# A change to a kernel

A Trainium2 kernel in Tile. Each change is traced through the code before it is run; then its result is given, and at the end why.

## The inputs

From the reference program:

~~~python
D_MODEL = 1024
BATCH = 1
SEQ = 128
DEPTH = 2
DEC_BATCH = 1
DEC_SEQ = 256
PAST_LEN = 128
GRID_W = 64
MIX_WIDTH = D_MODEL
A_WIDTH = MIX_WIDTH // 2
A_HEADS = 4
A_V_DIM = A_WIDTH // A_HEADS
A_QK_DIM = A_V_DIM // 2
B_WIDTH = MIX_WIDTH // 4
C_WIDTH = MIX_WIDTH - A_WIDTH - B_WIDTH
C_GROUPS = 4
C_GROUP_DIM = C_WIDTH // C_GROUPS
CHUNK = 128
CONV_W = 3
D_FF = 4 * D_MODEL
Q_BLOCK = 128
ROPE_BASE = 10000.0
ROPE_AXIS_DIM = A_QK_DIM // 2
IN_WIDTH = 3 * A_WIDTH + 3 * B_WIDTH + 2 * C_WIDTH
EPS = 1e-6
kernel_name = 'hybrid_diffattn_conv_chunkmlp_prefix_dit'
_drawn_inputs = setup_inputs
def setup_inputs(seed: int = 0) -> dict:
    key = jax.random.key(seed)
    ks = jax.random.split(key, 24)
    n = lambda k, s, sc: jax.random.normal(k, s, jnp.float32) * sc
    return {
        'x_prompt': n(ks[0], (BATCH, SEQ, D_MODEL), 1.0),
        'x_sample': n(ks[1], (DEC_BATCH, DEC_SEQ, D_MODEL), 1.0),
        'cache_k': n(ks[2], (DEC_BATCH, DEPTH, PAST_LEN, A_HEADS, 2 * A_QK_DIM), 1.0),
        'cache_v': n(ks[3], (DEC_BATCH, DEPTH, PAST_LEN, A_HEADS, A_V_DIM), 1.0),
        'c': n(ks[4], (DEC_BATCH, D_MODEL), 1.0),
        'c_ctx': n(ks[5], (D_MODEL,), 1.0),
        'w_mod': n(ks[6], (DEPTH, D_MODEL, 6 * D_MODEL), 0.5 * D_MODEL ** -0.5),
        'b_mod': n(ks[7], (DEPTH, 6 * D_MODEL), 0.02),
        'norm_mix': 1.0 + n(ks[8], (DEPTH, D_MODEL), 0.02),
        'norm_mlp': 1.0 + n(ks[9], (DEPTH, D_MODEL), 0.02),
        'w_in': n(ks[10], (DEPTH, D_MODEL, IN_WIDTH), D_MODEL ** -0.5),
        'lam_q1': n(ks[11], (DEPTH, A_QK_DIM), 0.1),
        'lam_k1': n(ks[12], (DEPTH, A_QK_DIM), 0.1),
        'lam_q2': n(ks[13], (DEPTH, A_QK_DIM), 0.1),
        'lam_k2': n(ks[14], (DEPTH, A_QK_DIM), 0.1),
        'subln': 1.0 + n(ks[15], (DEPTH, A_V_DIM), 0.02),
        'conv_w': n(ks[16], (DEPTH, CONV_W, B_WIDTH), CONV_W ** -0.5),
        'conv_b': n(ks[17], (DEPTH, B_WIDTH), 0.02),
        'w_s': n(ks[18], (DEPTH, C_GROUPS, CHUNK, CHUNK), CHUNK ** -0.5),
        'b_s': 1.0 + n(ks[19], (DEPTH, C_GROUPS, CHUNK), 0.02),
        'w_out': n(ks[20], (DEPTH, MIX_WIDTH, D_MODEL), MIX_WIDTH ** -0.5),
        'w_up': n(ks[21], (DEPTH, D_MODEL, D_FF), D_MODEL ** -0.5),
        'w_down': n(ks[22], (DEPTH, D_FF, D_MODEL), D_FF ** -0.5),
        'norm_final': 1.0 + n(ks[23], (D_MODEL,), 0.02),
    }
def setup_inputs(seed=0):
    import zlib
    import numpy as np
    out = dict(_drawn_inputs(seed))
    spreads = {}
    factors = {'norm_mix': 2.843,
     'norm_mlp': 4.576,
     'lam_q1': 6.32,
     'lam_k1': 6.1,
     'lam_q2': 7.442,
     'lam_k2': 8.0,
     'subln': 64.0,
     'conv_b': 24.869,
     'b_s': 25.344,
     'norm_final': 8.447,
     'cache_k': 8.0,
     'cache_v': 8.0}
    for name, (base, spread) in spreads.items():
        noise = np.random.default_rng([zlib.crc32(name.encode()), seed]).standard_normal(out[name].shape)
        drawn = base * np.exp(spread * noise) if base else spread * noise
        out[name] = __import__('jax').numpy.asarray(drawn.astype(out[name].dtype))
    for name, factor in factors.items():
        out[name] = (out[name] * factor).astype(out[name].dtype)
    return out
~~~

## The kernel

This version passes the check below. Lines that stand in the diff are not repeated here, as marked.

~~~python
import math
from contextlib import ExitStack
import concourse.bass as bass
import concourse.tile as tile
from concourse import mybir
from concourse._compat import with_exitstack
F32 = mybir.dt.float32
F32R = mybir.dt.float32r
AF = mybir.ActivationFunctionType
ALU = mybir.AluOpType
AX = mybir.AxisListType
P = 128
DM = 1024
KT = DM // P
DEPTH = 2
TP = 128
TS = 256
T = TP + TS
NH = 4
GRID_W = 64
EPS = 1e-6
FT = 4 * DM // P
HALF = FT // 2
GROUPS = ((0, 0, TP), (1, TP, T))
S_BMOD, S_NMIX, S_NMLP, S_SUBLN, S_CW, S_CB = 0, 48, 56, 64, 65, 71
# ... lines 26 to 38 stand in the diff
    work = ctx.enter_context(tc.tile_pool(name="work", bufs=2))
    ps = ctx.enter_context(tc.tile_pool(name="ps", bufs=1, space=bass.MemoryType.PSUM))
# ... lines 41 to 55 stand in the diff
    sct = const.tile([P, KT, 32], F32, name="sct")
    nc.vector.memset(sct, 0.0)
    se = const.tile([P, KT, 2], F32, name="se")
    nc.scalar.activation(se, c_sb, AF.Exp, scale=-1.0)
    nc.vector.tensor_scalar_add(se, se, 1.0)
    nc.vector.reciprocal(se, se)
    nc.vector.tensor_mul(sct[:, :, 0:2], c_sb, se)
    state = {"chunk": 0}
    def raw_chunk(src):
# ... lines 65 to 77 stand in the diff
        return ps.tile([P, 512], F32, tag="acc", name=name, bufs=4)
    def misc_tile(name="misc"):
        return ps.tile([P, 512], F32, tag="misc", name=name, bufs=3)
    def mm3(out, w, a, wsl, asl, first, last):
        (wh, wl), (ah, al) = w, a
        mm(out, wh[wsl], ah[asl], start=first, stop=False)
        mm(out, wh[wsl], al[asl], start=False, stop=False)
        mm(out, wl[wsl], ah[asl], start=False, stop=last)
# ... lines 86 to 132 stand in the diff
        elif dt == 1:
            stat["acc"] = work.tile([P, T], F32, name="sacc", bufs=1)
# ... lines 135 to 152 stand in the diff
        return y
# ... lines 154 to 160 stand in the diff
            )
        for g, a, b in GROUPS:
            nc.scalar.activation(hh[:, dt, a:b], t[:, a:b], AF.Identity, bias=shift[:, dt, g : g + 1])
        for g, a, b in GROUPS:
            nc.vector.scalar_tensor_tensor(
                hl[:, dt, a:b], t[:, a:b], shift[:, dt, g : g + 1], hh[:, dt, a:b].bitcast(F32),
                ALU.add, ALU.subtract,
            )
    def scaled(dt, scale):
        for g, a, b in GROUPS:
            nc.scalar.activation(hh[:, dt, a:b], x[:, dt, a:b], AF.Identity, scale=scale[:, dt, g : g + 1])
        for g, a, b in GROUPS:
            nc.vector.scalar_tensor_tensor(
                hl[:, dt, a:b], x[:, dt, a:b], scale[:, dt, g : g + 1], hh[:, dt, a:b].bitcast(F32),
                ALU.mult, ALU.subtract,
            )
    def shift_columns(shift):
        nc.scalar.copy(hh[:, :, T:TE], shift)
        nc.vector.tensor_sub(hl[:, :, T:TE], shift, hh[:, :, T:TE].bitcast(F32))
    def residual(dt, pacc, gate):
        for g, a, b in GROUPS:
# ... lines 182 to 200 stand in the diff
                for tt in range(T // P):
                    ah = a[0][:, kt, tt * P : tt * P + P]
                    al = a[1][:, kt, tt * P : tt * P + P]
                    o = out[tt][:, 0:width]
                    mm(o, ah, wh[:, cols], start=(kt == 0), stop=False)
                    mm(o, ah, wl[:, cols], start=False, stop=False)
                    mm(o, al, wh[:, cols], start=False, stop=(kt == KT - 1))
        return out
    zp = [const.tile([P, T + 3], F32, name=f"zp{i}") for i in range(2)]
# ... lines 210 to 221 stand in the diff
        nc.vector.reduce_sum(s2, pr, axis=AX.X)
        nc.scalar.activation(s2, s2, AF.Exp)
        nc.vector.tensor_sub(neg_lam[:, d : d + 1], s2[:, 1:2], s2[:, 0:1])
# ... lines 225 to 301 stand in the diff
                )
            nc.vector.reciprocal(s, s)
            nc.vector.tensor_scalar_mul(s[:, 1:2], s[:, 1:2], neg_lam[:, d : d + 1])
            nc.vector.tensor_scalar_mul(e[:, 1, 0:nk], e[:, 1, 0:nk], s[:, 1:2])
            nc.vector.scalar_tensor_tensor(e[:, 0, 0:nk], e[:, 0, 0:nk], s[:, 0:1], e[:, 1, 0:nk], ALU.mult, ALU.add)
            return e
        at_tiles = {}
        def transpose_unit(h, u, e):
            nk = TP if u == 0 else T
            pt = misc_tile("pt")
            for j in range(nk // P):
                nc.tensor.transpose(pt[:, j * P : j * P + P], e[:, 0, j * P : j * P + P], ident)
            if u == 0:
                at_tiles[h] = (
                    work.tile([P, P], F32, name="atp"),
                    work.tile([P, 3, TS], F32, name="ats"),
                )
                nc.scalar.copy(at_tiles[h][0], pt[:, 0:P])
            else:
                nc.scalar.copy(
                    at_tiles[h][1][:, :, (u - 1) * P : u * P], pt[:, 0:T].rearrange("p (j q) -> p j q", j=3)
                )
        def attend_out(h):
            atp, ats = at_tiles[h]
            cols = slice(h * P, h * P + P)
            po = misc_tile("po")
            mm(po[:, 0:TP], v_t[:, 0, cols], atp, start=True, stop=True)
            for j, vv in enumerate((cv_t[:, cols], v_t[:, 1, cols], v_t[:, 2, cols])):
                mm(po[:, TP:T], vv, ats[:, j, :], start=(j == 0), stop=(j == 2))
# ... lines 331 to 344 stand in the diff
            for u in range(3):
                e = attend_unit(h, u)
                transpose_unit(h, u, e)
            attend_out(h)
        def conv(ct):
# ... lines 350 to 355 stand in the diff
                nc.vector.tensor_mul(z[:, s0 + off : s1 + off], px[:, s0:s1], gc[:, s0:s1])
            w = lambda i: sm[:, lay + S_CW + 2 * i + ct : lay + S_CW + 2 * i + ct + 1]
            b = sm[:, lay + S_CB + ct : lay + S_CB + ct + 1]
            cz = work.tile([P, T + 1], F32, name="cz", tag="tB", bufs=2)
# ... lines 360 to 378 stand in the diff
                g = 2 * ct + g2
# ... lines 380 to 418 stand in the diff
            scaled(dt, amlp[d])
            stat_tile(dt)
        order = (4, 5, 0, 1, 2, 6, 7, 3)
        for i0 in range(0, KT, 2):
            wts = [chunk() for _ in range(2)]
# ... lines 424 to 430 stand in the diff
        rstd = None
        for f in range(2):
            ah = wpool.tile([P, HALF, T], F32R, tag="hidH", name="ah")
            al = wpool.tile([P, HALF, T], F32R, tag="hidL", name="al")
# ... lines 435 to 453 stand in the diff
                pt = acc_tile("pdn")
                for c in range(2):
                    w = chunk()
                    for k in range(8):
# ... lines 458 to 475 stand in the diff
    return np.ascontiguousarray(w[:, cols : cols + P].reshape(KT, P, P).transpose(1, 0, 2)).reshape(P, 1024)
def _pack(inp):
    import numpy as np
    A = {k: np.asarray(v) for k, v in inp.items()}
# ... lines 480 to 493 stand in the diff
                chunks.append(_tiles(w, base + ct * P))
        wv = w[:, VS0 : VS0 + 256].reshape(2, 4, P, 256).transpose(0, 2, 1, 3)
        chunks += list(wv.reshape(2, P, 1024))
        for ct in range(2):
            chunks.append(_tiles(w, U0 + ct * P))
        for i in range(KT):
            chunks.append(_tiles(A["w_out"][d], i * P))
        for f in range(2):
            for i in range(HALF):
                chunks.append(_tiles(A["w_up"][d], (f * HALF + i) * P))
            for dt in range(KT):
                for c in range(2):
# ... lines 506 to 532 stand in the diff
                    (tok % GRID_W).astype(np.float32)[None] * inv[:, None]])
    cos, sin = np.cos(ang), np.sin(ang)
    cs = np.stack([cos, cos], 1).reshape(64, TS)
    sn = np.stack([-sin, sin], 1).reshape(64, TS)
    out["rope"] = np.stack([np.tile(cs, (2, 1)), np.tile(sn, (2, 1))], 1).astype(np.float32)
    out["ident"] = np.eye(P, dtype=np.float32)
    return {k: np.ascontiguousarray(v) for k, v in out.items()}
def kernel(**inputs):
    import numpy as np
    import concourse.bacc as bacc
    from concourse.bass_utils import run_bass_kernel_spmd
    packed = _pack(inputs)
    nc = bacc.Bacc("TRN2", target_bir_lowering=False, num_devices=1)
    arrays, args = {}, []
    for name, a in packed.items():
        arrays[f"in_{name}_dram"] = a
        args.append(nc.dram_tensor(f"in_{name}_dram", a.shape, mybir.dt.from_np(a.dtype), kind="ExternalInput").ap())
    for i, (shape, dtype) in enumerate(_OUTS):
        args.append(nc.dram_tensor(f"out_{i}_dram", shape, mybir.dt.from_np(np.dtype(dtype)), kind="ExternalOutput").ap())
    with tile.TileContext(nc) as tc:
        dit_kernel(tc, *args)
    r = run_bass_kernel_spmd(nc, [arrays], core_ids=[0]).results[0]
    y = r["out_0_dram"].reshape(DM, T).T
    y_prompt = np.ascontiguousarray(y[:TP])[None]
    y_sample = np.ascontiguousarray(y[TP:])[None]
    new_k = np.ascontiguousarray(r["out_1_dram"].transpose(0, 3, 1, 2))[None]
    new_v = r["out_2_dram"].reshape(1, DEPTH, TP, NH, P)
    return y_prompt, y_sample, new_k, new_v
~~~

## The check

Each version is built for the chip and then run in the instruction-level simulator with its race detector on. The run must end, and the outputs must be finite and agree with the reference within bounds. A version can fail by a data race, a semaphore race, a deadlock, NaN or inf, wrong values, a read of memory that it has not written, or a refusal by the build. The simulator fills memory that was never written with NaN and refuses most reads of bytes that still belong to an earlier tile. Tile gives a tile its slot at its first write; tiles of one tag take their slots in the order in which the code first writes them, while other ready work may be reordered; a deadlock over slots is found when the kernel is built.

## Change 1, to the kernel above

~~~diff
--- before.py
+++ after.py
@@ -26,13 +26,10 @@
 S_LAYER = 73
 S_FINAL = DEPTH * S_LAYER
 S_ALL = S_FINAL + KT
-B_LAM, B_BS = 0, 256
-B_LAYER = 512
-B_ALL = DEPTH * B_LAYER
 Q0, K0, V0, GB0, GC0, XI0, U0, VS0 = 0, 512, 1024, 1536, 1792, 2048, 2304, 2560
 TE = T + 2
 @with_exitstack
-def dit_kernel(ctx, tc, xT, cT, wmod, wall, ck, cv, ws, small, big, rope, ident_in, yT, kT_out, v_out):
+def dit_kernel(ctx, tc, xT, cT, wmod, wmodT, wall, ck, cv, ws, lam, bs_in, small, rope, ident_in, yT, kT_out, v_out):
     nc = tc.nc
     const = ctx.enter_context(tc.tile_pool(name="const", bufs=1))
     wpool = ctx.enter_context(tc.tile_pool(name="wpool", bufs=1))
@@ -41,15 +38,15 @@
     mm = nc.tensor.matmul
     c_sb = const.tile([P, KT, 2], F32, name="c_sb")
     nc.sync.dma_start(c_sb, cT)
+    ident = const.tile([P, P], F32, name="ident")
+    nc.scalar.dma_start(ident, ident_in)
     x = const.tile([P, KT, T], F32, name="x")
     sm = const.tile([P, S_ALL], F32, name="sm")
-    bg = const.tile([P, B_ALL], F32, name="bg")
+    nc.scalar.dma_start(sm, small)
+    bs = const.tile([P, DEPTH, 2, P], F32, name="bs")
     rp = const.tile([P, 2, TS], F32, name="rp")
-    ident = const.tile([P, P], F32, name="ident")
     ones_d = const.tile([P, P], F32, name="ones_d")
     nc.vector.memset(ones_d, 1.0 / DM)
-    ones_h = const.tile([P, P], F32, name="ones_h")
-    nc.vector.memset(ones_h, 1.0 / P)
     eps_t = const.tile([P, 1], F32, name="eps_t")
     nc.vector.memset(eps_t, EPS)
     nc.scalar.preload_act_table_set("natural_log_exp_and_others")
@@ -65,13 +62,16 @@
         r = wpool.tile([P, 1024], F32, tag="raw", name="raw", bufs=6)
         nc.sync.dma_start(r, src)
         return r
-    def chunk():
+    def chunk(r=None):
         i = state["chunk"]
         state["chunk"] = i + 1
-        r = raw_chunk(wall[i])
-        hi = wpool.tile([P, 1024], F32R, tag="whi", name="whi", bufs=5)
+        if r is None:
+            r = raw_chunk(wall[i])
+        else:
+            nc.sync.dma_start(r, wall[i])
+        hi = wpool.tile([P, 1024], F32R, tag="whi", name="whi", bufs=4)
         nc.scalar.copy(hi, r)
-        lo = wpool.tile([P, 1024], F32R, tag="wlo", name="wlo", bufs=5)
+        lo = wpool.tile([P, 1024], F32R, tag="wlo", name="wlo", bufs=4)
         nc.vector.tensor_sub(lo, r, hi.bitcast(F32))
         return hi, lo
     def acc_tile(name="acc"):
@@ -86,47 +86,70 @@
     modv = [const.tile([P, 6, KT, 2], F32, name=f"modv{d}") for d in range(DEPTH)]
     amix = [const.tile([P, KT, 2], F32, name=f"amix{d}") for d in range(DEPTH)]
     amlp = [const.tile([P, KT, 2], F32, name=f"amlp{d}") for d in range(DEPTH)]
-    def mod_steps():
-        for d in range(DEPTH):
-            for pr in range(3):
-                pm = ps.tile([P, 512], F32, tag="mod", name="pm", bufs=1)
-                for kt in range(KT):
-                    w = [raw_chunk(wmod[d, pr, kt, i]) for i in range(2)]
-                    for j in range(4):
-                        mm(
-                            pm[32 * j : 32 * j + 32, :],
-                            sct[:, kt, :],
-                            w[j // 2][:, 512 * (j % 2) : 512 * (j % 2) + 512],
-                            start=(kt == 0),
-                            stop=(kt == KT - 1),
-                        )
-                    if kt < KT - 1:
-                        yield
-                tr = work.tile([P, 2 * KT, 32], F32, name="tr", bufs=1)
-                nc.vector.transpose(tr.rearrange("p a b -> p (a b)"), pm)
-                mv = modv[d][:, 2 * pr : 2 * pr + 2].rearrange("p a b g -> p (a b) g")
-                base = d * S_LAYER + S_BMOD + pr * 2 * KT
-                nc.vector.tensor_add(
-                    mv, tr[:, :, 0:2], sm[:, base : base + 2 * KT].unsqueeze(2).to_broadcast([P, 2 * KT, 2])
-                )
-                if pr != 1:
-                    o = d * S_LAYER + (S_NMIX if pr == 0 else S_NMLP)
+    def mod_done(d, v, base):
+        o = d * S_LAYER + S_BMOD + v * KT
+        nc.vector.tensor_add(modv[d][:, v], base, sm[:, o : o + KT].unsqueeze(2).to_broadcast([P, KT, 2]))
+        if v in (1, 4):
+            o = d * S_LAYER + (S_NMIX if v == 1 else S_NMLP)
+            nc.vector.scalar_tensor_tensor(
+                (amix if v == 1 else amlp)[d],
+                modv[d][:, v],
+                1.0,
+                sm[:, o : o + KT].unsqueeze(2).to_broadcast([P, KT, 2]),
+                ALU.add,
+                ALU.mult,
+            )
+    def mod_products():
+        for i, (d, v) in enumerate(MOD_PE):
+            pm = ps.tile([P, 256], F32, tag="mod", name="pm", bufs=1)
+            for kt in range(KT):
+                w = raw_chunk(wmod[i, kt])
+                for j in range(4):
+                    mm(
+                        pm[32 * j : 32 * j + 32, :],
+                        sct[:, kt, :],
+                        w[:, 256 * j : 256 * j + 256],
+                        start=(kt == 0),
+                        stop=(kt == KT - 1),
+                    )
+                if kt < KT - 1:
+                    yield
+            tr = work.tile([P, KT, 32], F32, name="tr", tag="rtmp", bufs=1)
+            nc.vector.transpose(tr.rearrange("p a b -> p (a b)"), pm)
+            mod_done(d, v, tr[:, :, 0:2])
+            yield
+    cb = const.tile([P, 2, DM], F32, name="cb")
+    def spread_silu():
+        for g in range(2):
+            for half in range(2):
+                dg = work.tile([P, 4, P], F32, name="dg", tag="e")
+                for i in range(4):
+                    nc.vector.tensor_scalar_mul(dg[:, i], ident, sct[:, 4 * half + i, g : g + 1])
+                pb = acc_tile("pb")
+                mm(pb, ones_d, dg.rearrange("p a b -> p (a b)"), start=True, stop=True)
+                nc.scalar.mul(cb[:, g, 512 * half : 512 * half + 512], pb, float(DM))
+    def mod_sums():
+        for i, (d, v) in enumerate(MOD_DVE):
+            mr = work.tile([P, KT, 2], F32, name="mr", bufs=2)
+            for dt in range(KT):
+                w = raw_chunk(wmodT[i, dt])
+                for g in range(2):
+                    junk = work.tile([P, DM], mybir.dt.bfloat16, name="junk", tag="rope", bufs=1)
                     nc.vector.scalar_tensor_tensor(
-                        (amix if pr == 0 else amlp)[d],
-                        modv[d][:, 1 if pr == 0 else 4],
-                        1.0,
-                        sm[:, o : o + KT].unsqueeze(2).to_broadcast([P, KT, 2]),
-                        ALU.add,
-                        ALU.mult,
+                        junk, w, 1.0, cb[:, g], ALU.mult, ALU.mult, accum_out=mr[:, dt, g : g + 1]
                     )
-                yield
-    mods = mod_steps()
-    def advance(n):
+                if dt < KT - 1:
+                    yield
+            mod_done(d, v, mr)
+            yield
+    products = mod_products()
+    sums = mod_sums()
+    def advance(steps, n=1):
         for _ in range(n):
-            next(mods, None)
+            next(steps, None)
     stat = {}
-    def stat_tile(dt):
-        sq = work.tile([P, T], F32, name="sq", tag="tA", bufs=5)
+    def stat_tile(dt, end=False):
+        sq = work.tile([P, T], F32, name="sq", tag="tA", bufs=4)
         nc.scalar.activation(sq, x[:, dt, :], AF.Square)
         if dt == 0:
             stat["sq0"] = sq
@@ -135,18 +158,21 @@
             nc.vector.scalar_tensor_tensor(stat["acc"], stat["sq0"], 8.0 * EPS, sq, ALU.add, ALU.add)
         elif dt < KT - 1:
             nc.gpsimd.tensor_add(stat["acc"], stat["acc"], sq)
+        elif end:
+            stat["last"] = sq
         else:
-            stat["last"] = sq
+            nc.vector.tensor_add(stat["acc"], stat["acc"], sq)
     def rsqrt_refined(y, a, ms):
         nc.vector.tensor_mul(a, y, y)
         nc.vector.scalar_tensor_tensor(a, a, -0.5, ms, ALU.mult, ALU.mult)
         nc.vector.scalar_tensor_tensor(y, a, 1.5, y, ALU.add, ALU.mult)
-    def rstd_of_x():
+    def rstd_of_x(end=False):
         pm = misc_tile("pstat")
-        mm(pm[:, 0:T], ones_d, stat["acc"], start=True, stop=False)
-        mm(pm[:, 0:T], ones_d, stat["last"], start=False, stop=True)
+        mm(pm[:, 0:T], ones_d, stat["acc"], start=True, stop=not end)
+        if end:
+            mm(pm[:, 0:T], ones_d, stat["last"], start=False, stop=True)
         y = work.tile([P, T], F32, name="rstd", bufs=1)
-        a = work.tile([P, T], F32, name="rtmp", bufs=1)
+        a = work.tile([P, T], F32, name="rtmp", tag="rtmp", bufs=1)
         nc.scalar.activation(y, pm[:, 0:T], AF.Ln)
         nc.scalar.activation(y, y, AF.Exp, scale=-0.5)
         rsqrt_refined(y, a, pm[:, 0:T])
@@ -154,7 +180,7 @@
     hh = const.tile([P, KT, TE], F32R, name="hh")
     hl = const.tile([P, KT, TE], F32R, name="hl")
     def normed(dt, rstd, scale, shift):
-        t = work.tile([P, T], F32, name="t", tag="tA", bufs=5)
+        t = work.tile([P, T], F32, name="t", tag="tA", bufs=4)
         for g, a, b in GROUPS:
             nc.vector.scalar_tensor_tensor(
                 t[:, a:b], x[:, dt, a:b], scale[:, dt, g : g + 1], rstd[:, a:b], ALU.mult, ALU.mult
@@ -182,19 +208,19 @@
             nc.vector.scalar_tensor_tensor(
                 x[:, dt, a:b], pacc[:, a:b], gate[:, dt, g : g + 1], x[:, dt, a:b], ALU.mult, ALU.add
             )
-    def proj_tiles(a, n=1, cols=T, name="acc"):
-        w = [chunk() for _ in range(n)]
+    def proj_tiles(a, n=1, cols=T, name="acc", w=None):
+        w = w or [chunk() for _ in range(n)]
         pt = [acc_tile(name) for _ in range(n)]
         for kt in range(KT):
             for i in range(n):
                 mm3(pt[i][:, 0:cols], w[i], a, (slice(None), slice(kt * P, kt * P + P)),
                     (slice(None), kt, slice(0, cols)), kt == 0, kt == KT - 1)
         return pt
-    def proj_tokens(a, width):
+    def proj_tokens(a, width, ws=()):
         out = [acc_tile("nat") for _ in range(T // P)]
         per = 1024 // width
         for c in range(KT // per):
-            wh, wl = chunk()
+            wh, wl = ws[c] if c < len(ws) else chunk()
             for i in range(per):
                 kt = c * per + i
                 cols = slice(i * width, i * width + width)
@@ -210,12 +236,13 @@
     for z in zp:
         nc.gpsimd.memset(z, 0.0)
     ZSEG = ((0, TP, 1), (TP, T, 2))
+    KSEG = ((0, 0, TP, 0), (1, TP, T, 2 * TP))
     neg_lam = const.tile([P, DEPTH], F32, name="neg_lam")
     subg = const.tile([P, DEPTH], F32, name="subg")
     def lambdas(d):
         li = 0.8 - 0.6 * math.exp(-0.3 * d)
-        o = d * B_LAYER + B_LAM
-        lv = bg[:, o : o + 256].rearrange("p (a b) -> p a b", b=64)
+        lv = work.tile([P, 4, 64], F32, name="lv", tag="e")
+        nc.sync.dma_start(lv, lam[d])
         pr = work.tile([P, 2, 64], F32, name="lpr", bufs=1)
         nc.vector.tensor_mul(pr, lv[:, 0::2, :], lv[:, 1::2, :])
         s2 = work.tile([P, 2], F32, name="ls", bufs=1)
@@ -225,77 +252,115 @@
         nc.vector.tensor_scalar_add(neg_lam[:, d : d + 1], neg_lam[:, d : d + 1], -li)
         s = d * S_LAYER + S_SUBLN
         nc.vector.tensor_scalar_mul(subg[:, d : d + 1], sm[:, s : s + 1], 1.0 - li)
-    advance(4)
-    nc.sync.dma_start(x, xT)
-    nc.sync.dma_start(sm, small)
-    for dt in range(KT):
-        stat_tile(dt)
-    rstd = rstd_of_x()
-    advance(4)
+    def shift_products(raws, shift):
+        sh = const.tile([P, KT, 32], F32, name="sh")
+        nc.vector.memset(sh, 0.0)
+        nc.vector.tensor_copy(sh[:, :, 0:2], shift)
+        sel = const.tile([P, 2], F32, name="sel")
+        nc.vector.reduce_sum(sel, ident.rearrange("p (j g) -> p g j", j=4)[:, 0:2], axis=AX.X)
+        pb = misc_tile("psh")
+        for r in range(2):
+            for j in range(4):
+                kt = 4 * r + j
+                mm(pb[32 * j : 32 * j + 32, :], sh[:, kt, :], raws[:, :, kt * P : kt * P + P], start=(r == 0), stop=(r == 1))
+        sb = work.tile([P, 512], F32, name="shb", tag="e")
+        nc.scalar.copy(sb, pb)
+        po = misc_tile("psb")
+        for i in range(4):
+            mm(po[:, 2 * i : 2 * i + 2], sb[:, i * P : i * P + P], sel, start=True, stop=True)
+        return po
     for d in range(DEPTH):
         lay = d * S_LAYER
         a = (hh, hl)
-        y = wpool.tile([P, 2, KT, T], F32R, tag="hidH", name="y")
-        yh, yl = y[:, 0], y[:, 1]
-        qkv = wpool.tile([P, HALF * T], F32, tag="hidL", name="qkv")
-        q_t = qkv[:, 0:1536].rearrange("p (h t) -> p h t", h=NH)
-        k_t = qkv[:, 1536:3584].rearrange("p (h t) -> p h t", h=NH)
-        v_t = qkv[:, 3584:5120].rearrange("p (n c) -> p n c", n=3)
-        cv_t = qkv[:, 5120:5632]
-        wsT = work.tile([P, NH, P], F32, name="wsT", bufs=1)
-        def small_loads():
-            if d == 0:
-                nc.sync.dma_start(rp, rope)
-                nc.sync.dma_start(ident, ident_in)
-                nc.sync.dma_start(bg, big)
-                for i in range(DEPTH):
-                    lambdas(i)
-            nc.sync.dma_start(k_t[:, :, TP : 2 * TP], ck[d])
-            nc.sync.dma_start(cv_t, cv[d])
-            nc.sync.dma_start(wsT, ws[d])
+        if d == 0:
+            raws = wpool.tile([P, 4, 1024], F32, tag="hidH", name="raws")
+            advance(products, KT)
+            w = [chunk(raws[:, i]) for i in range(2)]
+            for dt in range(KT):
+                nc.sync.dma_start(x[:, dt], xT[:, dt])
+            for dt in range(KT):
+                scaled(dt, amix[d])
+            spread_silu()
+            pre = proj_tiles(a, 2, T, "pkq", w)
+            for dt in range(KT):
+                stat_tile(dt)
+            w = [chunk(raws[:, i]) for i in range(2, 4)]
+            pre += proj_tiles(a, 2, T, "pkq", w)
+            rstd = rstd_of_x()
+            advance(products, KT)
+        else:
+            pre = proj_tiles(a, 2, TE, "pkq")
+            rstd = rstd_of_x()
+            pre += proj_tiles(a, 2, TE, "pkq")
+        y = wpool.tile([P, 2, KT, T], F32R, tag="hidH", name="y") if d > 0 else None
+        mix = wpool.tile([P, HALF * T], F32, tag="hidL", name="mix")
+        q_t = mix[:, 0:768].rearrange("p (h t) -> p h t", h=2)
+        k_t = mix[:, 768:1792].rearrange("p (h t) -> p h t", h=2)
+        v_t = mix[:, 1792:3328].rearrange("p (n c) -> p n c", n=3)
+        cv_t = mix[:, 3328:3840]
+        wsT = mix[:, 3840:4352].rearrange("p (g t) -> p g t", g=NH)
+        vsn = mix[:, 4352:5120].rearrange("p (n c) -> p n c", n=3)
         def split_y(i, yf):
-            nc.scalar.copy(yh[:, i], yf)
-            nc.vector.tensor_sub(yl[:, i], yf, yh[:, i].bitcast(F32))
+            nc.scalar.copy(y[:, 0, i], yf)
+            nc.vector.tensor_sub(y[:, 1, i], yf, y[:, 0, i].bitcast(F32))
         def rope_apply(t):
-            sh = work.tile([P, TS], F32, name="rsh")
+            rt = work.tile([P, 2, TS], F32, name="rt", tag="rope", bufs=1)
+            sh, t1 = rt[:, 0], rt[:, 1]
             nc.vector.stream_shuffle(sh, t, [(i + 16) % 32 for i in range(32)])
             nc.gpsimd.tensor_mul(sh, sh, rp[:, 1])
-            t1 = work.tile([P, TS], F32, name="rt1")
             nc.gpsimd.tensor_mul(t1, t, rp[:, 0])
             nc.gpsimd.tensor_add(t, t1, sh)
+        parts = {}
         def finish_qk(h):
-            rope_apply(k_t[:, h, 2 * TP :])
-            nc.sync.dma_start(kT_out[d, h], k_t[:, h, 0:TP])
-            rope_apply(q_t[:, h, TP:T])
-        KSEG = ((0, 0, TP, 0), (1, TP, T, 2 * TP))
+            q, k = q_t[:, h % 2], k_t[:, h % 2]
+            nc.sync.dma_start(k[:, TP : 2 * TP], ck[d, h])
+            nc.sync.dma_start(kT_out[d, h], k[:, 0:TP])
+            rope_apply(k[:, 2 * TP :])
+            rope_apply(q[:, TP:T])
+            qs = work.tile([P, 2, TS], F32R, name="qs")
+            kh = work.tile([P, 2, T], F32R, name="kh")
+            kl = work.tile([P, T], F32R, name="kl")
+            lo, hi = slice(0, 64), slice(64, 128)
+            for c, (own, other) in enumerate(((lo, hi), (hi, lo))):
+                nc.scalar.copy(qs[own, c], q[own, TP:T])
+                nc.scalar.copy(kh[own, c], k[own, TP:])
+                nc.scalar.copy(kh[other, c], k[own, TP:])
+                nc.vector.tensor_sub(qs[other, c], q[own, TP:T], qs[own, c].bitcast(F32))
+                nc.vector.tensor_sub(kl[own], k[own, TP:], kh[own, c].bitcast(F32))
+            parts[h] = qs, kh, kl
+        def qk_evict(h, pk, pq, rstd):
+            for g, s0, s1, off in KSEG:
+                nc.vector.tensor_mul(k_t[:, h % 2, off : off + s1 - s0], pk[:, s0:s1], rstd[:, s0:s1])
+            nc.vector.scalar_tensor_tensor(q_t[:, h % 2], pq[:, 0:T], 0.125, rstd, ALU.mult, ALU.mult)
+        def qk_shift(h, bias):
+            for g, s0, s1, off in KSEG:
+                kk = k_t[:, h % 2, off : off + s1 - s0]
+                nc.scalar.activation(kk, kk, AF.Identity, bias=bias[:, 2 * h, g : g + 1])
+                qq = q_t[:, h % 2, s0:s1]
+                nc.scalar.activation(qq, qq, AF.Identity, bias=bias[:, 2 * h + 1, g : g + 1])
         def qk_proj(h):
             (pk,) = proj_tiles(a, name="pk")
             for g, s0, s1, off in KSEG:
-                nc.scalar.copy(k_t[:, h, off : off + s1 - s0], pk[:, s0:s1])
+                nc.scalar.copy(k_t[:, h % 2, off : off + s1 - s0], pk[:, s0:s1])
+            advance(products, STEP[d])
             (pq,) = proj_tiles(a, name="pq")
-            nc.scalar.mul(q_t[:, h, :], pq[:, 0:T], 0.125)
-            finish_qk(h)
-        def qk_proj_scaled(h, rstd, pk, pq):
-            bias = work.tile([P, 2, 2], F32, name="bias", bufs=1)
-            nc.vector.tensor_copy(bias[:, 0], pk[:, T:TE])
-            nc.vector.tensor_scalar_mul(bias[:, 1], pq[:, T:TE], 0.125)
-            tk = work.tile([P, T], F32, name="tk", tag="tA", bufs=5)
-            nc.vector.tensor_mul(tk, pk[:, 0:T], rstd)
-            tq = work.tile([P, T], F32, name="tq", tag="tA", bufs=5)
-            nc.vector.scalar_tensor_tensor(tq, pq[:, 0:T], 0.125, rstd, ALU.mult, ALU.mult)
-            for g, s0, s1, off in KSEG:
-                nc.scalar.activation(k_t[:, h, off : off + s1 - s0], tk[:, s0:s1], AF.Identity, bias=bias[:, 0, g : g + 1])
-                nc.scalar.activation(q_t[:, h, s0:s1], tq[:, s0:s1], AF.Identity, bias=bias[:, 1, g : g + 1])
+            nc.scalar.mul(q_t[:, h % 2], pq[:, 0:T], 0.125)
             finish_qk(h)
         def attend_unit(h, u):
-            nk, k0 = (TP, 0) if u == 0 else (T, TP)
+            nk = TP if u == 0 else T
             nm = work.tile([P, 2], F32, name="nm")
-            e = work.tile([P, 2, T], F32, name="e")
+            e = work.tile([P, 2, T], F32, name="e", tag="e")
             s = work.tile([P, 2], F32, name="s")
+            qs, kh, kl = parts[h]
             for c in range(2):
                 sc = misc_tile("sc")
                 r = slice(64 * c, 64 * c + 64)
-                mm(sc[:, 0:nk], q_t[r, h, u * P : u * P + P], k_t[r, h, k0 : k0 + nk], start=True, stop=True)
+                if u == 0:
+                    mm(sc[:, 0:TP], q_t[r, h % 2, 0:TP], k_t[r, h % 2, 0:TP], start=True, stop=True)
+                else:
+                    cols = slice((u - 1) * P, u * P)
+                    mm(sc[:, 0:T], qs[:, c, cols], kh[:, c], start=True, stop=False)
+                    mm(sc[:, 0:T], qs[r, c, cols], kl[r], start=False, stop=True)
                 nc.vector.tensor_reduce(nm[:, c : c + 1], sc[:, 0:nk], AX.X, ALU.max, negate=True)
                 nc.scalar.activation(
                     e[:, c, 0:nk], sc[:, 0:nk], AF.Exp, bias=nm[:, c : c + 1], accum_out=s[:, c : c + 1]
@@ -331,14 +396,14 @@
             sq = work.tile([P, T], F32, name="osq", bufs=1)
             nc.scalar.activation(sq, po[:, 0:T], AF.Square)
             pm = misc_tile("pms")
-            mm(pm[:, 0:T], ones_h, sq, start=True, stop=True)
+            mm(pm[:, 0:T], ones_d, sq, start=True, stop=True)
             ms = work.tile([P, T], F32, name="oms", bufs=1)
-            nc.scalar.activation(ms, pm[:, 0:T], AF.Identity, bias=eps_t)
+            nc.scalar.activation(ms, pm[:, 0:T], AF.Identity, bias=eps_t, scale=float(DM // P))
             r = work.tile([P, T], F32, name="orr", bufs=1)
             nc.scalar.activation(r, ms, AF.Ln)
             nc.scalar.activation(r, r, AF.Exp, scale=-0.5)
             rsqrt_refined(r, sq, ms)
-            yf = work.tile([P, T], F32, name="yf", tag="tA", bufs=5)
+            yf = work.tile([P, T], F32, name="yf", tag="tA", bufs=4)
             nc.vector.scalar_tensor_tensor(yf, po[:, 0:T], subg[:, d : d + 1], r, ALU.mult, ALU.mult)
             split_y(h, yf)
         def attention(h):
@@ -350,6 +415,7 @@
             (pg,) = proj_tiles(a, name="pgc")
             gc = work.tile([P, T], F32, name="gc", tag="tB", bufs=2)
             nc.scalar.copy(gc, pg[:, 0:T])
+            advance(products, STEP[d])
             (px,) = proj_tiles(a, name="pxi")
             z = zp[ct]
             for s0, s1, off in ZSEG:
@@ -360,19 +426,17 @@
             nc.gpsimd.tensor_scalar(cz, z[:, 0 : T + 1], w(0), b, ALU.mult, ALU.add)
             nc.vector.scalar_tensor_tensor(cz, z[:, 1 : T + 2], w(1), cz, ALU.mult, ALU.add)
             nc.vector.scalar_tensor_tensor(cz, z[:, 2 : T + 3], w(2), cz, ALU.mult, ALU.add)
-            advance(STEP[d])
+            advance(products, 2 * STEP[d])
             (pb,) = proj_tiles(a, name="pgb")
-            yf = work.tile([P, T], F32, name="yf", tag="tA", bufs=5)
+            yf = work.tile([P, T], F32, name="yf", tag="tA", bufs=4)
             for s0, s1, off in ZSEG:
                 nc.vector.tensor_mul(yf[:, s0:s1], pb[:, s0:s1], cz[:, s0 + off - 1 : s1 + off - 1])
             split_y(NH + ct, yf)
         def chunk_mlp_tokens():
             nat = proj_tokens(a, 256)
-            vsn = work.tile([P, 3, 256], F32, name="vsn", bufs=1)
             for i, pt in enumerate(nat):
                 nc.scalar.copy(vsn[:, i, :], pt[:, 0:256])
-            return vsn
-        def chunk_mlp(ct, vsn):
+        def chunk_mlp(ct):
             (pu,) = proj_tiles(a, name="pu")
             pm = misc_tile("pmix")
             for g2 in range(2):
@@ -380,39 +444,58 @@
                 for i in range(3):
                     mm(pm[64 * g2 : 64 * g2 + 64, i * P : i * P + P], vsn[:, i, 64 * g : 64 * g + 64], wsT[:, g, :],
                        start=True, stop=True)
-            o = d * B_LAYER + B_BS + ct * P
             mx = work.tile([P, 3, P], F32, name="mx", tag="tB", bufs=2)
             nc.vector.tensor_add(
                 mx, pm[:, 0:T].rearrange("p (a b) -> p a b", a=3),
-                bg[:, o : o + P].unsqueeze(1).to_broadcast([P, 3, P]),
+                bs[:, d, ct].unsqueeze(1).to_broadcast([P, 3, P]),
             )
-            yf = work.tile([P, T], F32, name="yf", tag="tA", bufs=5)
+            yf = work.tile([P, T], F32, name="yf", tag="tA", bufs=4)
             nc.vector.tensor_mul(yf, pu[:, 0:T], mx.rearrange("p a b -> p (a b)"))
             split_y(NH + 2 + ct, yf)
+        bias = work.tile([P, 4, 2], F32, name="bias", bufs=1)
         if d > 0:
-            pk, pq = proj_tiles(a, 2, TE, "pkq")
-            rstd = rstd_of_x()
+            for i in range(4):
+                nc.vector.tensor_copy(bias[:, i], pre[i][:, T:TE])
+        for h in range(2):
+            qk_evict(h, pre[2 * h], pre[2 * h + 1], rstd)
+        if d == 0:
+            psh = shift_products(raws, modv[0][:, 0])
+            nc.vector.tensor_copy(bias, psh[:, 0:8].rearrange("p (i g) -> p i g", g=2))
+            y = wpool.tile([P, 2, KT, T], F32R, tag="hidH", name="y")
+        nc.vector.tensor_scalar_mul(bias[:, 1::2], bias[:, 1::2], 0.125)
         for dt in range(KT):
             normed(dt, rstd, amix[d], modv[d][:, 0])
-        small_loads()
-        if d > 0:
-            qk_proj_scaled(0, rstd, pk, pq)
-        nat = proj_tokens(a, 512)
+        vw = [chunk() for _ in range(2)]
+        if d == 0:
+            nc.sync.dma_start(rp, rope)
+            nc.sync.dma_start(bs, bs_in)
+        nc.sync.dma_start(cv_t, cv[d])
+        nc.sync.dma_start(wsT, ws[d])
+        nat = proj_tokens(a, 512, vw)
         for i, pt in enumerate(nat):
             nc.scalar.copy(v_t[:, i, :], pt)
         nc.sync.dma_start(v_out[d], v_t[:, 0, :])
-        for h in range(NH):
-            if h > 0 or d == 0:
-                qk_proj(h)
+        if d == 0:
+            for i in range(DEPTH):
+                lambdas(i)
+        for h in range(2):
+            qk_shift(h, bias)
+            finish_qk(h)
             attention(h)
-            advance(STEP[d])
+            advance(products, STEP[d])
+        for h in range(2, NH):
+            qk_proj(h)
+            attention(h)
+            advance(products, 2 * STEP[d])
         for ct in range(2):
             conv(ct)
-            advance(STEP[d])
-        vsn = chunk_mlp_tokens()
+            advance(products, 2 * STEP[d])
+            advance(sums, 2 * (1 - STEP[d]))
+        chunk_mlp_tokens()
         for ct in range(2):
-            chunk_mlp(ct, vsn)
-            advance(STEP[d])
+            advance(products, 2 * STEP[d])
+            chunk_mlp(ct)
+        advance(products, 2 * STEP[d])
         shift_columns(modv[d][:, 3])
         def finish_mixer(dt, pt):
             residual(dt, pt, modv[d][:, 2])
@@ -424,7 +507,7 @@
             outs = [acc_tile("po2") for _ in range(2)]
             for n, kt in enumerate(order):
                 for i in range(2):
-                    mm3(outs[i][:, 0:T], wts[i], (yh, yl), (slice(None), slice(kt * P, kt * P + P)),
+                    mm3(outs[i][:, 0:T], wts[i], (y[:, 0], y[:, 1]), (slice(None), slice(kt * P, kt * P + P)),
                         (slice(None), kt, slice(None)), n == 0, n == KT - 1)
             for i in range(2):
                 finish_mixer(i0 + i, outs[i])
@@ -435,19 +518,21 @@
             for i0 in range(0, HALF, 2):
                 n = 2 if i0 == 0 and f == 0 else 1
                 for i1 in range(i0, i0 + 2, n):
-                    pts = proj_tiles((hh, hl), n, TE, "pup")
+                    pts = proj_tiles(a, n, TE, "pup")
                     if rstd is None:
                         rstd = rstd_of_x()
                     for i, pt in enumerate(pts, i1):
-                        r = work.tile([P, T], F32, name="relu", tag="tA", bufs=5)
-                        bias = work.tile([P, 2], F32, name="ubias")
-                        nc.vector.tensor_copy(bias, pt[:, T:TE])
+                        r = work.tile([P, T], F32, name="relu", tag="tA", bufs=4)
+                        ub = work.tile([P, 2], F32, name="ub")
+                        nc.vector.tensor_copy(ub, pt[:, T:TE])
                         nc.vector.tensor_mul(r, pt[:, 0:T], rstd)
                         for g, s0, s1 in GROUPS:
-                            nc.scalar.activation(r[:, s0:s1], r[:, s0:s1], AF.Relu, bias=bias[:, g : g + 1])
-                        nc.scalar.activation(ah[:, i], r, AF.Square)
-                        nc.vector.tensor_mul(r, r, r)
+                            nc.scalar.activation(r[:, s0:s1], r[:, s0:s1], AF.Relu, bias=ub[:, g : g + 1])
+                        nc.scalar.activation(r, r, AF.Square)
+                        nc.scalar.copy(ah[:, i], r)
                         nc.vector.tensor_sub(al[:, i], r, ah[:, i].bitcast(F32))
+                if i0 % 4 >= UP_SKIP[2 * d + f]:
+                    advance(sums)
             if f == 1 and d + 1 < DEPTH:
                 shift_columns(modv[d + 1][:, 0])
             for dt in range(KT):
@@ -458,18 +543,26 @@
                         kt = c * 8 + k
                         mm3(pt[:, 0:T], w, (ah, al), (slice(None), slice(k * P, k * P + P)),
                             (slice(None), kt, slice(None)), kt == 0, kt == HALF - 1)
+                    if d == 0:
+                        advance(sums)
                 residual(dt, pt, modv[d][:, 5])
                 if f == 1:
-                    if d + 1 < DEPTH:
+                    last = d + 1 == DEPTH
+                    if not last:
                         scaled(dt, amix[d + 1])
-                    stat_tile(dt)
-                advance(2 if f == 0 else 1)
-    rstd = rstd_of_x()
+                    stat_tile(dt, last)
+                    if last:
+                        g = sm[:, S_FINAL + dt : S_FINAL + dt + 1]
+                        nc.scalar.activation(x[:, dt], x[:, dt], AF.Identity, scale=g)
+    rstd = rstd_of_x(True)
     for dt in range(KT):
-        t = work.tile([P, T], F32, name="t", tag="tA", bufs=5)
-        nc.vector.scalar_tensor_tensor(t, x[:, dt, :], sm[:, S_FINAL + dt : S_FINAL + dt + 1], rstd, ALU.mult, ALU.mult)
-        nc.sync.dma_start(yT[dt], t)
-STEP = (2, 0)
+        eng = nc.gpsimd if dt in (2, 5, 7) else nc.vector
+        eng.tensor_mul(x[:, dt], x[:, dt], rstd)
+        nc.sync.dma_start(yT[dt], x[:, dt])
+STEP = (1, 0)
+UP_SKIP = (0, 2, 0, 0)
+MOD_PE = ((0, 1), (0, 0), (0, 2), (0, 3), (0, 4))
+MOD_DVE = ((0, 5), (1, 1), (1, 0), (1, 2), (1, 3), (1, 4), (1, 5))
 _OUTS = [((KT, P, T), "float32"), ((DEPTH, NH, P, TP), "float32"), ((DEPTH, TP, 512), "float32")]
 def _tiles(w, cols):
     import numpy as np
@@ -480,14 +573,16 @@
     xt = np.concatenate([A["x_prompt"][0], A["x_sample"][0]], 0).T
     out = {"xT": xt.reshape(KT, P, T).transpose(1, 0, 2)}
     out["cT"] = np.stack([A["c_ctx"], A["c"][0]], 1).reshape(KT, P, 2).transpose(1, 0, 2)
-    wm = A["w_mod"].reshape(DEPTH, KT, P, 3, 2 * KT, 2, 2, 32)
-    out["wmod"] = wm.transpose(0, 3, 1, 5, 2, 6, 4, 7).reshape(DEPTH, 3, KT, 2, P, 1024)
+    wm = A["w_mod"].reshape(DEPTH, KT, P, 6, KT, 4, 32)
+    out["wmod"] = np.stack([wm[d, :, :, v].transpose(0, 1, 3, 2, 4) for d, v in MOD_PE]).reshape(-1, KT, P, 1024)
+    wm = A["w_mod"].reshape(DEPTH, DM, 6, KT, P)
+    out["wmodT"] = np.stack([wm[d, :, v].transpose(1, 2, 0) for d, v in MOD_DVE])
     chunks = []
     for d in range(DEPTH):
         w = A["w_in"][d]
         kq = [_tiles(w, base + h * P) for h in range(NH) for base in (K0, Q0)]
         wv = w[:, V0 : V0 + 512].reshape(4, 2, P, 512).transpose(0, 2, 1, 3)
-        ahead = 0 if d == 0 else 2
+        ahead = 4
         chunks += kq[:ahead] + list(wv.reshape(4, P, 1024)) + kq[ahead:]
         for ct in range(2):
             for base in (GC0, XI0, GB0):
@@ -506,27 +601,24 @@
                     r0 = f * 2048 + c * 1024
                     chunks.append(_tiles(A["w_down"][d][r0 : r0 + 1024], dt * P))
     out["wall"] = np.stack(chunks)
-    out["ck"] = A["cache_k"][0].transpose(0, 3, 2, 1)
+    out["ck"] = A["cache_k"][0].transpose(0, 2, 3, 1)
     out["cv"] = A["cache_v"][0].reshape(DEPTH, P, 512)
     out["ws"] = A["w_s"].transpose(0, 3, 1, 2)
     small = np.zeros((P, S_ALL), np.float32)
-    big = np.zeros((P, B_ALL), np.float32)
+    lam = np.stack([A[n] for n in ("lam_q1", "lam_k1", "lam_q2", "lam_k2")], 1)
+    out["lam"] = np.broadcast_to(lam[:, None], (DEPTH, P, 4, 64))
+    out["bs"] = np.repeat(A["b_s"].reshape(DEPTH, 2, 2, P), 64, 2).transpose(2, 0, 1, 3)
     col = lambda v: v.reshape(-1, P).T
     for d in range(DEPTH):
-        o, p = d * S_LAYER, d * B_LAYER
+        o = d * S_LAYER
         small[:, o + S_BMOD : o + S_BMOD + 48] = col(A["b_mod"][d])
         small[:, o + S_NMIX : o + S_NMIX + 8] = col(A["norm_mix"][d])
         small[:, o + S_NMLP : o + S_NMLP + 8] = col(A["norm_mlp"][d])
         small[:, o + S_SUBLN] = A["subln"][d]
         small[:, o + S_CW : o + S_CW + 6] = col(A["conv_w"][d])
         small[:, o + S_CB : o + S_CB + 2] = col(A["conv_b"][d])
-        for i, n in enumerate(("lam_q1", "lam_k1", "lam_q2", "lam_k2")):
-            big[:, p + B_LAM + 64 * i : p + B_LAM + 64 * i + 64] = A[n][d][None]
-        for ct in range(2):
-            big[:, p + B_BS + ct * P : p + B_BS + ct * P + P] = np.repeat(A["b_s"][d][2 * ct : 2 * ct + 2], 64, 0)
     small[:, S_FINAL:] = col(A["norm_final"])
     out["small"] = small
-    out["big"] = big
     inv = (10000.0 ** (-np.arange(0, 32, 2, dtype=np.float32) / np.float32(32))).astype(np.float32)
     tok = np.arange(TS)
     ang = np.stack([(tok // GRID_W).astype(np.float32)[None] * inv[:, None],
~~~

### Trace

1. The diff in order.
- Constants and signature: `big` is gone; `wmodT`, `lam` and `bs_in` are added.
- Loads: `ident` and `sm` move to the scalar queue. `bs` replaces `bg`, and `ones_h` is dropped.
- `chunk(r=None)`: tags `whi` and `wlo` go from 5 slots to 4.
- Modulation: split into `mod_products` (PE, tag `mod`) and `mod_sums` (Vector, `cb`, `junk`). `spread_silu` is added.
- `stat_tile`/`rstd_of_x`: an `end` flag; `tA` goes from 5 to 4.
- `shift_products`: new, reads `raws` in tag `hidH`.
- The layer: `mix` views in `hidL`, heads modulo 2, split F32R scores in `parts`, four `pre` tiles.
- Tail: `x` scaled and stored in place.
- Host packing: `wmod`, `wmodT`, `ck`, `lam`, `bs`, and `ahead = 4`.

2. Do argument order and dict order agree? `out` is filled xT, cT, wmod, wmodT, wall, ck, cv, ws, lam, bs, small, rope, ident. The signature lists the same thirteen in that order, so each pointer gets its own array.

3. `mod_products` layout. Host axes are (kt, P, 4, KT, 32), so w column = 256j+32a+r holds feature 128a+32j+r. The matmul puts it at pm[32j+m, 32a+r]. The 32×32 block transpose gives tr[32j+r, a, m], which is partition 32j+r of feature tile a. `tr[:, :, 0:2]` therefore matches `modv[d][:, v]`. The four column groups write different quadrants, so one `start` cannot clear another's bits.

4. Are products finished before use? Each takes 8 `next` calls. The first `advance(products, KT)` closes (0,1), which `scaled(dt, amix[0])` reads. The second closes (0,0), needed by `shift_products` and `normed`. Three remain, 24 calls. With STEP 1: heads 0 and 1 give 2; heads 2 and 3 give 3 each, total 8; each conv gives 1+2+2, total 18; the chunk mlps give 4, total 22; the last call gives 2, total 24. The 24th writes (0,4) and `amlp[0]`, just before `shift_columns(modv[0][:, 3])`.

5. Are sums finished in time? In d=0, f=0, the up loop gives 8, closing (0,5) before its first `residual`. The down loop gives 16, closing (1,1) and (1,0). f=1 up with skip 2 runs at i0=2,6,10,14: 4; down gives 16, total 44. `shift_columns(modv[1][:,0])` comes after 28, with (1,0) closed at 24. (1,2) and (1,3) close at 40. In d=1 the convs give 4, closing (1,4) at 48 before `finish_mixer`. f=0 up gives 8, closing (1,5) at 56. No modulation vector is read early.

6. `spread_silu`: `dg` is diagonal, `ones_d` is 1/1024, and the scale `float(DM)` undoes it. cb[:, g, k] is silu(k) on every partition. `wmodT[i, dt]` is [P, 1024] with the input feature along the row. The accumulated sum goes to F32 `mr`; only the discarded `junk` is bf16. Would a low-precision check object? The value kept is F32, and the Trainium skill says compute is FP32 internally on the Vector engine (VectorE: DVE Perf Modes). `junk` is 2048 bytes, equal to `rt` in the same tag, and every use ends before the next tile's first write.

7. `shift_products`. `raws` holds K0, Q0, K1, Q1, matching the first four entries of `kq`. For j, partitions 32j+g of `pb` get kt=j (start) and kt=4+j (stop). `sel` is 1 where p%32==g, from the loaded identity, so the second matmul sums the four quadrants. The second group makes four single matmuls at columns 2i in one bank, each with start. Does one wipe another? The Trainium skill (PSUM — Partial Sum Buffer) says start clears bits, not data, and none accumulates later, so all eight columns survive. `sh` is memset before its two columns are copied. The bias order 2h for K and 2h+1 for Q matches `qk_shift`, with 0.125 on odd rows.

8. Slots. PSUM is acc 4 + misc 3 + mod 1 = 8 banks. `pre` fills all four acc slots. Does anything ask for acc before eviction? `rstd_of_x` and `shift_products` use misc and the products use mod; the next acc is `nat`, after `qk_evict`. At d=0, `pb` tiles come before `pre`. `whi`/`wlo`: at most `vw` plus the next chunks are live, and two per pair elsewhere. `hidH`: `raws` is last read by `shift_products`, `y` is first written in `split_y`, and `ah` comes after the output projection. For d=1, `y` follows the last read of `ah`. `tA`: `sq0` and one more, or `last` at the end, within 4. No cycle appears.

9. `mix` views: q 0–768, k 768–1792, v to 3328, cv to 3840, wsT to 4352, vsn to 5120, inside 6144. Head k columns are 0–128 prompt, 128–256 cache, 256–512 sample. `ck[d, h]` fills 128–256 before `kh` reads `k[own, TP:]`, 384 columns. `kT_out` reads unroped 0–128 after `qk_shift`. Head 2 reuses head 0's region after its reads, in tracked tiles.

10. Scores. `qs[own]` is q high and `qs[other]` is q low, while `kh` holds k high in both halves. The first matmul gives qh·kh+ql·kh, the second qh·kl over rows r. That is the three-product form. `tensor_sub(qs[other, c], q[own...], qs[own...])` has both inputs starting in one quadrant; only the output moves. The second matmul overlaps the first's rows, and the Trainium skill states that matmuls complete in order (TensorE), so the accumulation into the bank is ordered.

11. Chunk order for both layers: four kq, four V, four kq, then GC, XI, GB twice, VS, U. The calls match. `bs` axes give [P, d, ct, 128]; `lam` gives q1, k1, q2, k2. The `ones_d` scale of 8 restores the mean over 128.

12. Space in padded bytes. const: x 12288, hh+hl 24704, cb 8192, zp 3136, bs+rp 4096, ident+ones 1024, sct+sh 2048, sm 640, modv 768, rest 512: 57408. wpool: 24576+32768+49152 = 106496. work: sacc, rstd, rtmp 4608; tA 6144; e 6144; rope 2048; qs, kh, kl 13312; atp, ats 7168; osq, oms, orr 4608; tB 3136; small ones 896: 48064. Total 211968 against about 212,800, so it fits by about 850.

13. Tail. `stat_tile(dt, last)` reads x before the in-place scale by `g`. `acc` holds tiles 0–6 and `last` tile 7, both added in `rstd_of_x(True)`. The GpSimd multiplies use SBUF only.

14. The forecast is a pass. The riskiest new access is the `raws` read in `shift_products`, closed by the first write of `y`, in `split_y`, coming after it and by the four `chunk(raws[:, i])` loads ahead. What stays uncertain is the narrow space margin and the builder's view of the bf16 `junk`.

Verdict before the run: it passes the check (chance of passing: 83 in 100).

### Result

The version passed the check.

## Why change 1 passed

A near version read memory that it had not written, or went out of bounds:

~~~text
RuntimeError: Attempt to read data for sbuf tensor amlp1_93 (id: 21) accessed memory that's uninitialized
~~~

From that version to this one:

~~~diff
--- before.py
+++ after.py
@@ -491,4 +491,5 @@
             conv(ct)
             advance(products, 2 * STEP[d])
+            advance(sums, 2 * (1 - STEP[d]))
         chunk_mlp_tokens()
         for ct in range(2):
~~~

The place where it could most easily have broken is how far `mod_sums` has advanced when layer 1 first reads `amlp[1]`. Each vector of `MOD_DVE` takes eight `advance(sums)` calls, the eighth running `mod_done`. `(1, 4)`, which writes `amlp[1]`, is the sixth entry, so it needs 48 calls.

Layer 0 gives 8 + 16 + 4 + 16 = 44: two up loops (`UP_SKIP` 0 and 2) and two down loops. The layer-1 convs give two each through `advance(sums, 2 * (1 - STEP[d]))`, because `STEP[1]` is 0. That makes 48, exactly enough before `scaled(dt, amlp[d])` in `finish_mixer`.

The near version lacks only that line. It stands at 44 there, so the read precedes the write in program order, and the message names `amlp1_93` as uninitialized. Tile orders a read behind writes already issued; it cannot supply a producer that the Python generator has not emitted yet. The rule comes from the code's call count and the message. The next need, `modv[1][:, 5]`, is met at 56, after the eight calls of layer 1's first up loop.

On a chip. No chip run of this version is shown, and a pass in the simulator leaves that open.

The trace in hindsight. Step 5 decided it: it counted 44, added "the convs give 4" and closed `(1,4)` at 48 before `finish_mixer`. One slip there: "(1,2) and (1,3) close at 40"; `(1, 2)` is the fourth entry and closes at 32, only `(1, 3)` at 40. The order of use is unaffected.

Step 14 named the `raws` read as the riskiest access, while the zero-margin count in step 5 is the place the near version broke. The byte total of step 12 recounts to 211968, leaving about 850. The pass settles its two open doubts for the build: the space fits, and the bf16 `junk` with an F32 `accum_out` is accepted.

To carry over. When a change spreads a producer over generator steps called from several loops, count the calls issued before each consumer's first read, per layer and with each skip or factor evaluated, and compare with the calls its vector needs.
